# Vector-engine signalling on `lo_made` for feed-forward weight pieces whose low half is completed by DMA

A Trainium2 kernel in raw Bass, reviewed for correctness before it was run.

## The reference

~~~python
import jax, jax.numpy as jnp
from jax import lax
import numpy as np
D_MODEL = 2048
BATCH = 1
SEQ = 256
DEPTH = 2
MIX_WIDTH = D_MODEL
HEAD_DIM = 128
ATTN_WIDTH = MIX_WIDTH // 2
N_HEADS = ATTN_WIDTH // HEAD_DIM
POOL_WIDTH = MIX_WIDTH - ATTN_WIDTH
POOL_WINDOWS = (2, 4, 8, 16)
N_POOL_GROUPS = len(POOL_WINDOWS)
POOL_GROUP = POOL_WIDTH // N_POOL_GROUPS
IN_WIDTH = 3 * ATTN_WIDTH + POOL_WIDTH
DILATED_CONFIGS = ((128, 1), (512, 4), (2048, 16))
Q_BLOCK = 64
ROPE_DIM = HEAD_DIM // 4
ROPE_THETA = 500000.0
D_FF = 4 * D_MODEL
EPS = 1e-6
NEG_BIG = -1e30
kernel_name = "hybrid_dilated_attn_multiscale_pool_encoder"
def rms_norm(x, g):
    xf = x.astype(jnp.float32)
    y = xf * lax.rsqrt(jnp.mean(xf * xf, axis=-1, keepdims=True) + EPS)
    return (y * g.astype(jnp.float32)).astype(x.dtype)
def partial_rope(x, positions):
    half = ROPE_DIM // 2
    inv_freq = jnp.power(ROPE_THETA, -jnp.arange(0, ROPE_DIM, 2, dtype=jnp.float32) / ROPE_DIM)
    ang = positions.astype(jnp.float32)[..., None] * inv_freq
    cos = jnp.cos(ang)[:, :, None, :]
    sin = jnp.sin(ang)[:, :, None, :]
    xr = x[..., :ROPE_DIM].astype(jnp.float32)
    x1, x2 = xr[..., :half], xr[..., half:]
    rot = jnp.concatenate([x1 * cos - x2 * sin, x2 * cos + x1 * sin], axis=-1)
    return jnp.concatenate([rot.astype(x.dtype), x[..., ROPE_DIM:]], axis=-1)
def dilated_window_attention(q, k, v, window, dilation):
    B, S, H, Dh = q.shape
    half = window // (2 * dilation)
    L = S // dilation
    nb = -(-L // Q_BLOCK)
    Lp = nb * Q_BLOCK
    kw = Q_BLOCK + 2 * half
    def to_sub(t):
        t = t.reshape(B, L, dilation, H, Dh).transpose(0, 2, 3, 1, 4)
        return jnp.pad(t, ((0, 0), (0, 0), (0, 0), (0, Lp - L), (0, 0)))
    qs, ks, vs = to_sub(q), to_sub(k), to_sub(v)
    qb = qs.reshape(B, dilation, H, nb, Q_BLOCK, Dh) * (Dh ** -0.5)
    pad = ((0, 0), (0, 0), (0, 0), (half, half), (0, 0))
    idx = jnp.arange(nb)[:, None] * Q_BLOCK + jnp.arange(kw)[None, :]
    kb = jnp.take(jnp.pad(ks, pad), idx, axis=3)
    vb = jnp.take(jnp.pad(vs, pad), idx, axis=3)
    s = jnp.einsum('brhnqd,brhnkd->brhnqk', qb, kb).astype(jnp.float32)
    key_pos = idx - half
    q_pos = jnp.arange(nb)[:, None] * Q_BLOCK + jnp.arange(Q_BLOCK)[None, :]
    rel = key_pos[:, None, :] - q_pos[:, :, None]
    valid = (jnp.abs(rel) <= half) & (key_pos[:, None, :] >= 0) & (key_pos[:, None, :] < L)
    s = jnp.where(valid, s, NEG_BIG)
    m = jnp.max(s, axis=-1, keepdims=True)
    p = jnp.exp(s - m)
    den = jnp.sum(p, axis=-1, keepdims=True)
    o = jnp.einsum('brhnqk,brhnkd->brhnqd', p.astype(vb.dtype), vb).astype(jnp.float32) / den
    lse = (m + jnp.log(den))[..., 0]
    o = o.reshape(B, dilation, H, Lp, Dh)[:, :, :, :L].transpose(0, 3, 1, 2, 4).reshape(B, S, H, Dh)
    lse = lse.reshape(B, dilation, H, Lp)[:, :, :, :L].transpose(0, 3, 1, 2).reshape(B, S, H)
    return o, lse
def dilated_mixture_attention(q, k, v):
    outs, lses = [], []
    for window, dilation in DILATED_CONFIGS:
        o, lse = dilated_window_attention(q, k, v, window, dilation)
        outs.append(o)
        lses.append(lse)
    w = jax.nn.softmax(jnp.stack(lses, axis=0), axis=0)
    out = jnp.sum(w[..., None] * jnp.stack(outs, axis=0), axis=0)
    return out.astype(q.dtype)
def multiscale_pool(u, w_pool, pool_scale):
    B, S, _ = u.shape
    uf = u.reshape(B, S, N_POOL_GROUPS, POOL_GROUP).astype(jnp.float32)
    c = jnp.pad(jnp.cumsum(uf, axis=1), ((0, 0), (1, 0), (0, 0), (0, 0)))
    pos = jnp.arange(S)
    outs = []
    for g, win in enumerate(POOL_WINDOWS):
        lo = jnp.clip(pos - win // 2, 0, S)
        hi = jnp.clip(pos + win // 2, 0, S)
        cnt = (hi - lo).astype(jnp.float32)[None, :, None]
        mean = (c[:, hi, g] - c[:, lo, g]) / cnt
        outs.append(mean - uf[:, :, g])
    pooled = jnp.stack(outs, axis=2).astype(u.dtype)
    y = jnp.einsum('bsgc,gcd->bsgd', pooled, w_pool)
    return y.reshape(B, S, POOL_WIDTH) * pool_scale
def hybrid_layer(x, positions, g_mix_pre, w_in, g_attn_out, w_pool, pool_scale, g_pool_out,
                 w_out, g_mix_post, g_ffn_pre, w_up, w_down, g_ffn_post):
    B, S, _ = x.shape
    h = rms_norm(x, g_mix_pre)
    proj = h @ w_in
    q = proj[..., :ATTN_WIDTH].reshape(B, S, N_HEADS, HEAD_DIM)
    k = proj[..., ATTN_WIDTH:2 * ATTN_WIDTH].reshape(B, S, N_HEADS, HEAD_DIM)
    v = proj[..., 2 * ATTN_WIDTH:3 * ATTN_WIDTH].reshape(B, S, N_HEADS, HEAD_DIM)
    u = proj[..., 3 * ATTN_WIDTH:]
    q = partial_rope(q, positions)
    k = partial_rope(k, positions)
    attn = dilated_mixture_attention(q, k, v).reshape(B, S, ATTN_WIDTH)
    pool = multiscale_pool(u, w_pool, pool_scale)
    mixed = jnp.concatenate([rms_norm(attn, g_attn_out), rms_norm(pool, g_pool_out)], axis=-1) @ w_out
    x = x + rms_norm(mixed, g_mix_post)
    f = jnp.square(jax.nn.relu(rms_norm(x, g_ffn_pre) @ w_up)) @ w_down
    return x + rms_norm(f, g_ffn_post)
def setup_inputs(seed: int = 0) -> dict:
    key = jax.random.key(seed)
    ks = jax.random.split(key, 16)
    f32 = jnp.float32
    def gain(k, n):
        return 1.0 + 0.05 * jax.random.normal(k, (DEPTH, n), f32)
    x = jax.random.normal(ks[0], (BATCH, SEQ, D_MODEL), f32)
    positions = jnp.broadcast_to(jnp.arange(SEQ, dtype=jnp.int32), (BATCH, SEQ))
    return {
        "x": x,
        "positions": positions,
        "g_mix_pre": gain(ks[1], D_MODEL),
        "w_in": jax.random.normal(ks[2], (DEPTH, D_MODEL, IN_WIDTH), f32) * D_MODEL ** -0.5,
        "g_attn_out": gain(ks[3], ATTN_WIDTH),
        "w_pool": jax.random.normal(ks[4], (DEPTH, N_POOL_GROUPS, POOL_GROUP, POOL_GROUP), f32) * POOL_GROUP ** -0.5,
        "pool_scale": 1.0 + 0.1 * jax.random.normal(ks[5], (DEPTH, POOL_WIDTH), f32),
        "g_pool_out": gain(ks[6], POOL_WIDTH),
        "w_out": jax.random.normal(ks[7], (DEPTH, MIX_WIDTH, D_MODEL), f32) * MIX_WIDTH ** -0.5,
        "g_mix_post": gain(ks[8], D_MODEL),
        "g_ffn_pre": gain(ks[9], D_MODEL),
        "w_up": jax.random.normal(ks[10], (DEPTH, D_MODEL, D_FF), f32) * D_MODEL ** -0.5,
        "w_down": jax.random.normal(ks[11], (DEPTH, D_FF, D_MODEL), f32) * D_FF ** -0.5,
        "g_ffn_post": gain(ks[12], D_MODEL),
    }
def reference(x, positions, g_mix_pre, w_in, g_attn_out, w_pool, pool_scale, g_pool_out,
              w_out, g_mix_post, g_ffn_pre, w_up, w_down, g_ffn_post):
    for l in range(DEPTH):
        x = hybrid_layer(x, positions, g_mix_pre[l], w_in[l], g_attn_out[l], w_pool[l],
                         pool_scale[l], g_pool_out[l], w_out[l], g_mix_post[l], g_ffn_pre[l],
                         w_up[l], w_down[l], g_ffn_post[l])
    return x
_drawn_inputs = setup_inputs
def setup_inputs(seed=0):
    import zlib
    import numpy as np
    out = dict(_drawn_inputs(seed))
    spreads = {}
    factors = {}
    for name, (base, spread) in spreads.items():
        noise = np.random.default_rng([zlib.crc32(name.encode()), seed]).standard_normal(out[name].shape)
        drawn = base * np.exp(spread * noise) if base else spread * noise
        out[name] = __import__('jax').numpy.asarray(drawn.astype(out[name].dtype))
    for name, factor in factors.items():
        out[name] = (out[name] * factor).astype(out[name].dtype)
    return out
~~~

## The kernel before

This version failed with a semaphore race:

~~~text
SemaphoreRace: DVE (I-7650) increments semaphore 117:lo_made from 205 to 206 and is not ordered after SP (I-8788)'s wait for it >= 205, which can be met by DVE (I-7632) (incremented it to 205) and also by this update: on hardware the wait may pass after either.
~~~

Parts that the change does not touch are left out, as marked.

~~~python
import numpy as np
import concourse.bass as bass
from concourse import mybir
F32 = mybir.dt.float32
F32R = mybir.dt.float32r
I32 = mybir.dt.int32
ALU = mybir.AluOpType
ACT = mybir.ActivationFunctionType
AX = mybir.AxisListType
P = 128
D = 2048
SEQ = 256
DEPTH = 2
T = SEQ // P
HALF_W = D // 2
HEADS = HALF_W // 128
WINDOWS = (2, 4, 8, 16)
GROUP = HALF_W // len(WINDOWS)
D_FF = 4 * D
ROPE = 32
THETA = 500000.0
EPS = 1e-6
NEG_BIG = -1e30
CH = 512
KT = D // P
PAIRS = 4
FF_GROUPS = D_FF // D
UNITS_A = 8
CHUNKS = D // CH
HU_B1 = 2 * UNITS_A
HU_B2 = HU_B1 + CHUNKS
HU_F = HU_B2 + CHUNKS
HU_GROUP = 4 * CHUNKS
HU_LAYER = HU_F + FF_GROUPS * HU_GROUP
ACC_B1 = UNITS_A
ACC_B2 = ACC_B1 + CHUNKS
ACC_F = ACC_B2 + CHUNKS
ACC_LAYER = ACC_F + FF_GROUPS * 2 * CHUNKS
TB_Y = 4
TB_QK = 6
TB_H2 = 14
TB_F = 18
TB_LAYER = TB_F + FF_GROUPS * CHUNKS
XG_Y = 8
XG_O = 12
XG_H2 = 16
XG_LAYER = 24
SQ_Y = 8
SQ_B2 = 10
SQ_H2 = 18
SQ_F = 26
SQ_LAYER = 34
RS_X1, RS_P, RS_A, RS_POST1, RS_X2, RS_POST2 = 0, 2, 3, 4, 6, 8
RS_LAYER = 10
COL_X1, COL_P, COL_A, COL_POST1, COL_X2, COL_POST2 = 0, 2, 4, 6, 8, 10
G_MIX, G_FFN, G_ATTN, G_POOL, G_LAYER = 0, 16, 32, 40, 48
Y_ORDER = [(0, 0), (1, 0), (0, 1), (1, 1)]
def mix_order(t, c):
    return 4 * (c // 2) + 2 * t + c % 2
def ff_order(t, c):
    return 2 * c + t
BAND = P + max(WINDOWS) // 2
BAND_AT = SEQ - BAND
RING = 2 * PAIRS
RAW = PAIRS
XG_SLOTS = 2
T_INIT = 2 * CHUNKS
def trunc_bits(v, bits):
    m, e = np.frexp(v)
    return float(np.ldexp(np.trunc(np.ldexp(m, bits)), int(e) - bits))
def build(nc, x_in, positions, g_mix_pre, w_in, g_attn_out, w_pool, pool_scale, g_pool_out,
          w_out, g_mix_post, g_ffn_pre, w_up, w_down, g_ffn_post, out):
    top = [((nc.sbuf_base + 31) // 32) * 32]
    def region(nbytes):
        at = top[0]
        top[0] += (nbytes + 31) // 32 * 32
        assert top[0] <= nc.sbuf_usable_end, top[0]
        return at
    def at(name, shape, dtype, offset):
        return nc.alloc_sbuf_tensor_at(name, shape, dtype, offset=offset)
    def own(name, shape, dtype=F32):
        return at(name, shape, dtype, region(4 * int(np.prod(shape[1:]))))
    x = own("x", [P, T, D])
    raw = own("raw", [P, RAW, 2 * CH])
    w_hi = own("w_hi", [P, RING, 2 * CH], F32R)
    w_lo = own("w_lo", [P, RING, 2 * CH], F32R)
    r_h = region(2 * 4 * KT * SEQ)
    h_hi = at("h_hi", [P, KT, SEQ], F32R, r_h)
    h_lo = at("h_lo", [P, KT, SEQ], F32R, r_h + 4 * KT * SEQ)
    qk_t = at("qk_t", [P, 2, 2 * SEQ], F32, r_h)
    probs = at("probs", [P, 2, T, SEQ], F32, r_h + 4096)
    probs_t = at("probs_t", [P, 2, T, SEQ], F32, r_h + 8192)
    o_sq = at("o_sq", [P, 2 * SEQ], F32, r_h + 12288)
    o_sqsum = at("o_sqsum", [P, 2 * SEQ], F32, r_h + 14336)
    r_f = region(2 * 4 * KT * SEQ)
    f_hi = at("f_hi", [P, KT, SEQ], F32R, r_f)
    f_lo = at("f_lo", [P, KT, SEQ], F32R, r_f + 4 * KT * SEQ)
    w_pool_s = at("w_pool_s", [P, len(WINDOWS) * 2, GROUP], F32, r_f)
    scale_row = at("scale_row", [P, HALF_W], F32, r_f + 4 * KT * SEQ)
    r_acc = region(4 * T * D)
    acc = at("acc", [P, T, D], F32, r_acc)
    pooled_t = at("pooled_t", [P, 2 * len(WINDOWS), SEQ], F32, r_acc)
    tmp_i = at("tmp_i", [P, T, SEQ], I32, r_acc)
    tmp = [at(f"tmp{n}", [P, T, SEQ], F32, r_acc + 2048 * (n + 1)) for n in range(3)]
    r_qkv = region(4 * 6 * T * CH)
    assert r_qkv == r_acc + 4 * T * D
    proj = at("proj", [P, UNITS_A, T, CH], F32, r_acc + 4 * D)
    y = at("y", [P, 2, T, CH], F32, r_acc + 4 * D)
    junk = at("junk", [P, CH], F32, r_qkv + 4 * T * CH)
    junk_y = at("junk_y", [P, 2, CH], F32, r_acc)
    act_f = at("act_f", [P, T, CH], F32, r_qkv)
    post_row = own("post_row", [P, D])
    r_xg = region(4 * XG_SLOTS * CH)
    xg = at("xg", [P, XG_SLOTS, CH], F32, r_xg)
    rope_tmp = at("rope_tmp", [P, 4, 4, 4, ROPE // 2], F32, r_xg)
    ident = own("ident", [P, P])
    bias = own("bias", [P, T, SEQ])
    band = own("band", [P, len(WINDOWS), T, BAND])
    rows_mix = at("rows_mix", [2 * KT, P], F32, r_f)
    rows_others = at("rows_others", [4 * KT, P], F32, r_f + 4 * P)
    gains_d = own("gains_d", [P, 2, DEPTH + 1, KT])
    gains_half = own("gains_half", [P, 2, DEPTH + 1, KT // 2])
    gain = own("gain", [P, G_LAYER])
    cos_t = own("cos_t", [P, T, ROPE // 2])
    sin_t = own("sin_t", [P, T, ROPE // 2])
    pos_i = own("pos_i", [P, T], I32)
    ss_x = own("ss_x", [P, T, CHUNKS])
    ss_post = own("ss_post", [P, T, CHUNKS])
    ss_p = own("ss_p", [P, T])
    mean_sq = own("mean_sq", [P, 12])
    rstd = own("rstd", [P, 12])
    neg_max = own("neg_max", [P, HEADS, T])
    den = own("den", [P, HEADS, T])
    rden = own("rden", [P, HEADS, T])
    minus_half = own("minus_half", [P, 2])
    ones = own("ones", [P, 1])
    warm = own("warm", [P, 1])
    rt = [own(f"rt{n}", [P, T, ROPE // 2]) for n in range(6)]
    rt_i = own("rt_i", [P, T, ROPE // 2], I32)
    pos_f = own("pos_f", [P, T])
    freq = own("freq", [P, ROPE // 2])
    acc_bank = [nc.alloc_psum_tensor(f"acc_bank{t}", [P, CH], F32) for t in range(T)]
    t_bank = [nc.alloc_psum_tensor(f"t_bank{n}", [P, CH], F32) for n in range(2)]
    s_bank = [nc.alloc_psum_tensor(f"s_bank{n}", [P, CH], F32) for n in range(2)]
    o_bank = nc.alloc_psum_tensor("o_bank", [P, CH], F32)
    ssa_bank = nc.alloc_psum_tensor("ssa_bank", [P, CH], F32)
    sem = nc.alloc_semaphore
    gains_loaded, others_loaded, pos_loaded = (sem("gains_loaded"), sem("others_loaded"),
                                               sem("pos_loaded"))
    ones_made, warm_done = sem("ones_made"), sem("warm_done")
    x_loaded = [sem(f"x_loaded{n}") for n in range(3)]
    raw_loaded = [sem(f"raw_loaded{p}") for p in range(RAW)]
    pool_w_loaded, scale_loaded = sem("pool_w_loaded"), sem("scale_loaded")
    post_row_loaded = sem("post_row_loaded")
    stored = sem("stored")
    hi_made, lo_made, w_used = sem("hi_made"), sem("lo_made"), sem("w_used")
    acc_done = sem("acc_done")
    acc_free = [sem(f"acc_free{t}") for t in range(T)]
    tb_done = [sem(f"tb_done{n}") for n in range(2)]
    tb_free = [sem(f"tb_free{n}") for n in range(2)]
    x_ready, xg_ready = sem("x_ready"), sem("xg_ready")
    st_hi, st_lo = sem("st_hi"), sem("st_lo")
    sq_done, mean_ready, rstd_ready = sem("sq_done"), sem("mean_ready"), sem("rstd_ready")
    post_ready = sem("post_ready")
    f_ready, fhi_made, flo_made = sem("f_ready"), sem("fhi_made"), sem("flo_made")
    setup_done, gains_turned, gains_ready, gain_ready = (sem("setup_done"), sem("gains_turned"),
                                                         sem("gains_ready"), sem("gain_ready"))
    ident_made, table_step, band_ready, bias_ready = (sem("ident_made"), sem("table_step"),
                                                      sem("band_ready"), sem("bias_ready"))
    angle_ready, rope_table_ready = sem("angle_ready"), sem("rope_table_ready")
    pooled_done, pooled_ready, y_done, y_ready = (sem("pooled_done"), sem("pooled_ready"),
                                                  sem("y_done"), sem("y_ready"))
    rope_step = sem("rope_step")
    s_done, score_ready, max_ready = sem("s_done"), sem("score_ready"), sem("max_ready")
    exp_done, rden_ready, prob_ready = sem("exp_done"), sem("rden_ready"), sem("prob_ready")
    o_done, o_squared, o_summed = sem("o_done"), sem("o_squared"), sem("o_summed")
    ssa_done = sem("ssa_done")
    neg_made = sem("neg_made")
    lo_landed = [sem(f"lo_landed{n}") for n in range(4)]
    def h_cols(t):
        return slice(t * P, (t + 1) * P)
    def c_cols(c):
        return slice(c * CH, (c + 1) * CH)
    ld = bass.ds
    def f_out(dst, u, t):
        return dst[:, ld(u * 4, 4), h_cols(t)]
    def result_stands(eng, t, result, hu):
        if t == 0:
            eng.wait_ge(acc_done, result + 1)
        else:
            eng.wait_ge(w_used, RING + PAIRS * hu + PAIRS)
    def summed_unit(l, g, c):
        return (l * (FF_GROUPS - 2) + g - 1) * (CHUNKS - 1) + c - 1
    with nc.Block() as block:
        @block.sync
        def _(sp):
            sp.dma_start(rows_mix[:, :], g_mix_pre.rearrange("l (k p) -> (l k) p", p=P)
                         ).then_inc(gains_loaded, 16)
            x_rows = x_in[0].rearrange("(t p) d -> t p d", p=P)
            sp.dma_start(x[:, 0, 0:D // 2], x_rows[0][:, 0:D // 2]).then_inc(x_loaded[0], 16)
            def load_half(w, l, row, col, hu):
                for p in range(PAIRS):
                    sp.wait_ge(lo_made, hu * PAIRS + p + 1)
                    src = w[ld(l, 1), ld(row + p * 2 * P, 2 * P), ld(col, CH)]
                    sp.dma_start(raw[:, p, :].rearrange("p (k c) -> p k c", k=2),
                                 src.rearrange("a (k p) c -> p (a k) c", p=P)
                                 ).then_inc(raw_loaded[p], 16)
            def load_unit(w, l, row, col, hu):
                load_half(w, l, row, col, hu)
                load_half(w, l, row + HALF_W, col, hu + 1)
            def load_post_row(g, l):
                src = g[ld(l, 1), :].to_broadcast([P, D])
                sp.dma_start(post_row[:, :], src).then_inc(post_row_loaded, 16)
            def load_group(l, g):
                hu = l * HU_LAYER + HU_F + g * HU_GROUP
                with sp.Fori(0, CHUNKS) as u:
                    load_unit(w_up, l, 0, g * D + u * CH, hu + u * 2)
                with sp.Fori(0, CHUNKS) as c:
                    load_unit(w_down, l, g * D, c * CH, hu + 2 * CHUNKS + c * 2)
            with sp.Fori(0, DEPTH) as l:
                hu = l * HU_LAYER
                with sp.Fori(0, 2) as u:
                    load_unit(w_in, l, 0, 3 * HALF_W + u * CH, hu + u * 2)
                sp.wait_ge(acc_done, l * ACC_LAYER + 1)
                sp.dma_start(w_pool_s[:, :, :],
                             w_pool[ld(l, 1)].rearrange("a g (c p) d -> p (a g c) d", p=P)
                             ).then_inc(pool_w_loaded, 16)
                sp.dma_start(scale_row[:, :], pool_scale[ld(l, 1), :].to_broadcast([P, HALF_W])
                             ).then_inc(scale_loaded, 16)
                with sp.Fori(0, 6) as u:
                    load_unit(w_in, l, 0, u * CH, hu + 4 + u * 2)
                sp.wait_ge(post_ready, T_INIT + l * 4 * CHUNKS)
                load_post_row(g_mix_post, l)
                with sp.Fori(0, CHUNKS) as c:
                    load_half(w_out, l, HALF_W, c * CH, hu + HU_B1 + c)
                with sp.Fori(0, CHUNKS) as c:
                    load_half(w_out, l, 0, c * CH, hu + HU_B2 + c)
                with sp.Fori(0, FF_GROUPS - 1) as g:
                    load_group(l, g)
                sp.wait_ge(post_ready, T_INIT + l * 4 * CHUNKS + 2 * CHUNKS)
                load_post_row(g_ffn_post, l)
                load_group(l, FF_GROUPS - 1)
            out_rows = out[0].rearrange("(t p) d -> t p d", p=P)
            for t in range(T):
                for c in range(CHUNKS):
                    sp.wait_ge(x_ready, 16 * DEPTH + t * CHUNKS + c + 1)
                    sp.dma_start(out_rows[t][:, c_cols(c)], x[:, t, c_cols(c)]).then_inc(stored, 16)
            sp.wait_ge(stored, 16 * T * CHUNKS)
        @block.tensor
        def _(pe):
            def pair(t, p, hu, half, hi, lo, k0, bank, first, last, result):
                slot = half * PAIRS + p
                begin, end = first and p == 0, last and p == PAIRS - 1
                if begin:
                    pe.wait_ge(acc_free[t], result + 1)
                if t == 0:
                    pe.wait_ge(lo_made, hu * PAIRS + p + 1 + RAW)
                for k in range(2):
                    kt = k0 + 2 * p + k
                    xh, xl = hi[:, kt, h_cols(t)], lo[:, kt, h_cols(t)]
                    wh = w_hi[:, slot, c_cols(k)]
                    wl = w_lo[:, slot, c_cols(k)]
                    pe.matmul(bank[:, :], xh, wh, start=begin and k == 0, stop=False)
                    pe.matmul(bank[:, :], xh, wl, start=False, stop=False)
                    mm = pe.matmul(bank[:, :], xl, wh, start=False, stop=end and k == 1)
                if t == 1:
                    mm.then_inc(w_used, 1)
                elif end:
                    mm.then_inc(acc_done, 1)
            def lo_by_dma(l, g, c):
                def before(n, p):
                    if n < 2 and p % 2:
                        pe.wait_ge(lo_landed[2 * n + p // 2], 16 * summed_unit(l, g, c) + 16)
# ... lines 274 to 293 left out
            def h_first_unit(l, h):
# ... lines 295 to 302 left out
                return before
            pe.sem_inc(w_used, RING)
            for n in range(2):
                pe.sem_inc(acc_free[n], 1)
            pe.wait_ge(ident_made, 2)
            pe.wait_ge(gains_loaded, 16)
# ... lines 309 to 315 left out
            with pe.Fori(0, DEPTH) as l:
# ... lines 317 to 454 left out
                for c0 in range(0, CHUNKS, 2):
                    for t in range(T):
                        for c in (c0, c0 + 1):
                            for p in range(PAIRS):
# ... lines 459 to 465 left out
                                if (c, t, p) == (0, 0, 0):
                                    pe.wait_ge(o_summed, l * 4 + 4)
                                    for tt in range(T):
                                        for e in range(2):
                                            o = e * SEQ + tt * P
                                            mm = pe.matmul(ssa_bank[:, tt:tt + 1],
                                                           o_sqsum[:, o:o + P], ones[:, :],
                                                           start=e == 0, stop=e == 1)
                                    mm.then_inc(ssa_done, 1)
# ... lines 475 to 522 left out
        def _(act):
# ... lines 524 to 564 left out
            act.wait_ge(ones_made, 1)
            act.copy(warm[:, :], ones[:, :]).then_inc(warm_done, 1)
            x_rows = x_in[0].rearrange("(t p) d -> t p d", p=P)
            act.wait_ge(x_loaded[0], 16)
# ... lines 569 to 630 left out
                        h = 2 * c + e
                        act.wait_ge(max_ready, l * HEADS + h + 1)
                        for t in range(T):
                            ex = act.activation(probs[:, e, t, :], probs[:, e, t, :], ACT.Exp,
                                                bias=neg_max[:, h, t:t + 1],
                                                accum_out=den[:, h, t:t + 1])
                            ex.then_inc(exp_done, 1)
                take_proj(l, 7, 0)
                take_qk(0)
                split_hi(hu0 + 16, 0)
                exponentials(0)
                split_hi(hu0 + 17, 1, (0,))
                take_proj(l, 7, 1)
                def take_probs_t(c):
                    for e in range(2):
                        act.wait_ge(tb_done[e], l * TB_LAYER + TB_QK + 2 * c + 2)
                        act.copy(probs_t[:, e, :, :],
                                 t_bank[e][:, :].rearrange("p (k n) -> p k n", k=2)
                                 ).then_inc(tb_free[e], 1)
                def take_mix(t, c):
                    act.wait_ge(rstd_ready, T + l * RS_LAYER + RS_P + 1)
                    result_stands(act, t, a0 + ACC_B1 + c, hu0 + HU_B1 + c)
                    act.mul(acc[:, t, c_cols(c)], acc_bank[t][:, :],
                            rstd[:, COL_P + t:COL_P + t + 1]).then_inc(acc_free[t], 1)
                for c in range(CHUNKS):
                    hu = hu0 + HU_B1 + c
                    take_probs_t(c)
                    act.wait_ge(o_done, l * 4 + c + 1)
                    if c > 0:
                        act.wait_ge(o_summed, l * 4 + c)
                    act.activation(o_sq[:, :], o_bank[:, :], ACT.Square).then_inc(o_squared, 1)
                    if c + 1 < CHUNKS:
                        take_qk(c + 1)
                    if c > 0:
                        take_mix(1, c - 1)
                    stationary_hi(xg0 + XG_O + c, f_hi[:, 2 * c:2 * c + 2, :], c % 2, 2)
                    split_hi(hu + 1, 1 - c % 2, (1, 2, 3))
                    if c + 1 < CHUNKS:
                        exponentials(c + 1)
                    take_mix(0, c)
                    split_hi(hu + 2, c % 2, (0,))
                take_mix(1, CHUNKS - 1)
                split_hi(hu0 + HU_B2 + 1, 1, (1, 2, 3))
                def post_square(base, n, result, t, c):
                    act.wait_ge(acc_free[t], 1 + result + 1)
                    act.wait_ge(sq_done, l * SQ_LAYER + base + n)
                    act.activation(junk[:, :], acc[:, t, ld(c * CH, CH)], ACT.Square,
                                   accum_out=ss_post[:, t, ld(c, 1)]).then_inc(sq_done, 1)
                def mix_square(t, c):
                    post_square(SQ_B2, mix_order(t, c), a0 + ACC_B2 + c, t, c)
                mix_square(0, 0)
                mix_square(0, 1)
                split_hi(hu0 + HU_B2 + 2, 0)
                mix_square(1, 0)
                split_hi(hu0 + HU_B2 + 3, 1)
                mix_square(1, 1)
                hu_f = hu0 + HU_F
                mix_square(0, 2)
                mix_square(0, 3)
                split_hi(hu_f, 0)
                h_chunks(l, 1, (0, 1))
                mix_square(1, 2)
                h_chunks(l, 1, (2, 3))
                split_hi(hu_f + 1, 1, (0,))
                mix_square(1, 3)
                def activate(g, u, t):
                    act.wait_ge(rstd_ready, T + l * RS_LAYER + RS_X2 + t + 1)
                    result_stands(act, t, a0 + ACC_F + g * 8 + u,
                                  hu0 + HU_F + g * HU_GROUP + u * 2 + 1)
                    act.activation(act_f[:, t, :], acc_bank[t][:, :], ACT.Relu,
                                   scale=rstd[:, COL_X2 + t:COL_X2 + t + 1]
                                   ).then_inc(acc_free[t], 1)
                    act.wait_ge(acc_free[t], 1 + a0 + ACC_F + g * 8 + u + 1)
                    act.activation(act_f[:, t, :], act_f[:, t, :], ACT.Square
                                   ).then_inc(f_ready, 1)
                def f_chunk_hi(g, u, t):
                    act.wait_ge(tb_done[t], l * TB_LAYER + TB_F + g * 4 + u + 1)
                    act.copy(f_out(f_hi, u, t), t_bank[t][:, :].rearrange("p (k n) -> p k n", k=4)
                             ).then_inc(fhi_made, 1)
                def up_unit(g, u, hu):
                    activate(g, u, 0)
                    split_hi(hu + 2, 0)
                    f_chunk_hi(g, u, 0)
                    split_hi(hu + 3, 1, (0, 1, 2))
                    activate(g, u, 1)
                    split_hi(hu + 3, 1, (3,))
                    f_chunk_hi(g, u, 1)
                def group(g, first, last):
                    hu = hu0 + HU_F + g * HU_GROUP
                    if first:
                        h_first_unit(l, 1, hu)
                    with act.Fori(0, CHUNKS) as u:
                        up_unit(g, u, hu + u * 2)
                    if not last:
                        split = split_hi if first else split_hi_neg
                        with act.Fori(0, CHUNKS - 1) as c:
                            split(hu + 8 + c * 2 + 2, 0)
                            split(hu + 8 + c * 2 + 3, 1)
                        split_hi(hu + HU_GROUP, 0)
                        split_hi(hu + HU_GROUP + 1, 1)
                        return
                    r = a0 + ACC_F + g * 8 + CHUNKS
                    with act.Fori(0, CHUNKS - 1) as c:
                        post_square(SQ_F, c * 2, r + c, 0, c)
                        split_hi(hu + 8 + c * 2 + 2, 0)
                        split_hi(hu + 8 + c * 2 + 3, 1)
                        post_square(SQ_F, c * 2 + 1, r + c, 1, c)
                    c = CHUNKS - 1
                    post_square(SQ_F, 2 * c, r + c, 0, c)
                    with act.If(l < DEPTH - 1):
                        split_hi(hu + HU_GROUP, 0)
                        h_chunks(l + 1, 0, (0, 1))
                        h_chunks(l + 1, 0, (2, 3))
                        split_hi(hu + HU_GROUP + 1, 1, (0,))
                    post_square(SQ_F, 2 * c + 1, r + c, 1, c)
                    act.wait_ge(sq_done, (l + 1) * SQ_LAYER)
                group(0, True, False)
                with act.Fori(1, FF_GROUPS - 1) as g:
                    group(g, False, False)
                group(FF_GROUPS - 1, False, True)
        @block.vector
        def _(dve):
            def split_lo(hu, half, which=range(PAIRS)):
                for p in which:
                    dve.wait_ge(hi_made, hu * PAIRS + p + 1)
                    slot = half * PAIRS + p
                    dve.tensor_tensor(w_lo[:, slot, :], raw[:, p, :],
                                      w_hi[:, slot, :].bitcast(F32), ALU.subtract
                                      ).then_inc(lo_made, 1)
            def split_lo_even(l, g, c, hu, half):
                for p in range(PAIRS):
                    if p % 2 == 0:
                        split_lo(hu, half, (p,))
                    else:
                        dve.wait_ge(neg_made, 4 * summed_unit(l, g, c) + 2 * half + p // 2 + 1)
                        dve.sem_inc(lo_made, 1)
            def scaled(i, slot, bank, g, k):
                dve.wait_ge(st_lo, i + 1)
                dve.tensor_tensor(
                    xg[:, slot, :].rearrange("p (k n) -> p k n", k=k),
                    bank[:, :].rearrange("p (k n) -> p k n", k=k),
                    gain[:, g:g + k, None].to_broadcast([P, k, CH // k]), ALU.mult
                    ).then_inc(xg_ready, 1)
            def mean(col, src):
                dve.tensor_scalar(src, src, 1.0 / D, EPS, ALU.mult, ALU.add,
                                  accum_out=mean_sq[:, col:col + 1]).then_inc(mean_ready, 1)
            def add_posts(l, h, which):
                for i in which:
                    t, c = i // CHUNKS, i % CHUNKS
                    col = (COL_POST2, COL_POST1)[h] + t
                    dve.wait_ge(rstd_ready, l * RS_LAYER + h * (RS_POST1 + T) + t + 1)
                    dve.wait_ge(post_ready, l * 4 * CHUNKS + h * (2 * CHUNKS)
                                + (ff_order, mix_order)[h](t, c) + 1)
                    dve.scalar_tensor_tensor(x[:, t, c_cols(c)], acc[:, t, c_cols(c)],
                                             rstd[:, col:col + 1], x[:, t, c_cols(c)],
                                             ALU.mult, ALU.add).then_inc(x_ready, 1)
            def h_chunks(l, h, which):
                for i in which:
                    dve.wait_ge(tb_done[i % 2], l * TB_LAYER + (0, TB_H2)[h] + i // 2 + 1)
                    scaled(l * XG_LAYER + (0, XG_H2)[h] + i, i % 2, t_bank[i % 2],
                           (G_MIX, G_FFN)[h] + 4 * (i % CHUNKS), 4)
            def mean_x(l, h, t):
                dve.wait_ge(sq_done, l * SQ_LAYER + (0, SQ_H2)[h] + 4 + 4 * t)
                mean((COL_X1, COL_X2)[h] + t, ss_x[:, t, :])
            def h_first_unit(l, h, hu):
                add_posts(l, h, (4, 5))
                split_lo(hu + 1, 1, (2, 3))
                mean_x(l, h, 0)
                h_chunks(l, h, (4, 5))
                add_posts(l, h, (6, 7))
                h_chunks(l, h, (6, 7))
            dve.sem_inc(lo_made, RAW)
            dve.sem_inc(flo_made, T)
            dve.memset(ones[:, :], 1.0).then_inc(ones_made, 1)
            dve.memset(rstd[:, :], 1.0).then_inc(setup_done, 1)
            dve.memset(acc[:, 1, :], 0.0).then_inc(setup_done, 1)
            dve.memset(gains_d[:, :, DEPTH, :], 0.0).then_inc(setup_done, 1)
            dve.memset(gains_half[:, :, DEPTH, :], 0.0).then_inc(setup_done, 1)
            dve.wait_ge(gains_turned, 1)
            dve.tensor_copy(gain[:, G_MIX:G_MIX + KT], s_bank[0][:, 0:KT]).then_inc(gain_ready, 1)
            dve.tensor_copy(gains_d[:, 0, 0:DEPTH, :],
                            s_bank[0][:, 0:2 * KT].rearrange("p (l k) -> p l k", l=DEPTH)
                            ).then_inc(gains_ready, 1)
            dve.wait_ge(x_loaded[0], 16)
            dve.sem_inc(x_ready, 2)
            dve.wait_ge(gain_ready, 1)
            h_chunks(0, 0, (0, 1))
            split_lo(0, 0, (0, 1))
            dve.wait_ge(x_loaded[1], 16)
            dve.sem_inc(x_ready, 2)
            h_chunks(0, 0, (2, 3))
            split_lo(0, 0, (2, 3))
            dve.wait_ge(gains_turned, 2)
            half = KT // 2
            for at_col, n, src in ((G_FFN, KT, 0), (G_ATTN, half, 2 * KT), (G_POOL, half, 3 * KT)):
                dve.tensor_copy(gain[:, at_col:at_col + n], s_bank[1][:, src:src + n]
                                ).then_inc(gain_ready, 1)
            dve.tensor_copy(gains_d[:, 1, 0:DEPTH, :],
                            s_bank[1][:, 0:2 * KT].rearrange("p (l k) -> p l k", l=DEPTH)
                            ).then_inc(gains_ready, 1)
            for n in range(2):
                src = s_bank[1][:, (2 + n) * KT:(3 + n) * KT]
                dve.tensor_copy(gains_half[:, n, 0:DEPTH, :],
                                src.rearrange("p (l k) -> p l k", l=DEPTH)).then_inc(gains_ready, 1)
            split_lo(1, 1, (0, 1))
            dve.wait_ge(gain_ready, 4)
            dve.wait_ge(gains_ready, 4)
            dve.wait_ge(setup_done, 4)
            dve.wait_ge(x_loaded[2], 16)
            with dve.Fori(0, DEPTH) as l:
                hu0 = l * HU_LAYER
                a0 = l * ACC_LAYER
                xg0 = l * XG_LAYER
                h_first_unit(l, 0, hu0)
                split_lo(hu0 + 2, 0)
                mean_x(l, 0, 1)
                split_lo(hu0 + 3, 1)
                with dve.Fori(1, 6) as u:
                    split_lo(hu0 + u * 2 + 2, 0)
                    split_lo(hu0 + u * 2 + 3, 1)
                dve.wait_ge(rope_table_ready, 2)
                dve.wait_ge(st_lo, xg0 + XG_Y + XG_SLOTS)
                hr = ROPE // 2
                for t in range(T):
                    dve.wait_ge(acc_free[t], 1 + a0 + 6)
                    qk = proj[:, 2:6, t, :].rearrange("p u (h d) -> p u h d", d=P)
                    x1, x2 = qk[:, :, :, 0:hr], qk[:, :, :, hr:ROPE]
                    cs = cos_t[:, t, None, None, :].to_broadcast([P, 4, 4, hr])
                    sn = sin_t[:, t, None, None, :].to_broadcast([P, 4, 4, hr])
                    step = l * 12 + t * 6
                    if t:
                        dve.wait_ge(rope_step, step)
                    for n, (a, b) in enumerate(((x1, cs), (x2, sn), (x2, cs), (x1, sn))):
                        dve.tensor_tensor(rope_tmp[:, n], a, b, ALU.mult).then_inc(rope_step, 1)
                    dve.wait_ge(rope_step, step + 4)
                    dve.tensor_tensor(x1, rope_tmp[:, 0], rope_tmp[:, 1], ALU.subtract
                                      ).then_inc(rope_step, 1)
                    dve.tensor_tensor(x2, rope_tmp[:, 2], rope_tmp[:, 3], ALU.add
                                      ).then_inc(rope_step, 1)
                dve.wait_ge(rope_step, l * 12 + 12)
                def scale_pooled(g):
                    dve.wait_ge(y_done, l * 4 + g + 1)
                    row = scale_row[:, g * GROUP:(g + 1) * GROUP]
                    dve.tensor_tensor(y[:, g // 2, :, (g % 2) * GROUP:(g % 2 + 1) * GROUP],
                                      s_bank[g % 2][:, :].rearrange("p (t n) -> p t n", t=T),
                                      row[:, None, :].to_broadcast([P, T, GROUP]), ALU.mult
                                      ).then_inc(y_ready, 1)
                dve.wait_ge(scale_loaded, l * 16 + 16)
                split_lo(hu0 + 14, 0, (0, 1))
                scale_pooled(0)
                scale_pooled(1)
                split_lo(hu0 + 14, 0, (2, 3))
                split_lo(hu0 + 15, 1, (0, 1))
                scale_pooled(2)
                scale_pooled(3)
                split_lo(hu0 + 15, 1, (2, 3))
                for i in range(4):
                    t, c = Y_ORDER[i]
                    dve.wait_ge(tb_done[i % 2], l * TB_LAYER + TB_Y + i // 2 + 1)
                    scaled(xg0 + XG_Y + i, i % 2, t_bank[i % 2], G_POOL + 4 * c, 4)
                for t in range(T):
                    dve.wait_ge(sq_done, l * SQ_LAYER + SQ_Y + t + 1)
                dve.tensor_scalar(mean_sq[:, COL_P:COL_P + 2], ss_p[:, :], 1.0 / HALF_W, EPS,
                                  ALU.mult, ALU.add).then_inc(mean_ready, 1)
                def masked_scores(c):
                    for e in range(2):
                        h = 2 * c + e
                        dve.wait_ge(s_done, l * HEADS + h + 1)
                        if c > 0:
                            dve.wait_ge(tb_done[e], l * TB_LAYER + TB_QK + 2 * c)
                        dve.scalar_tensor_tensor(
# ... lines 902 to 1044 left out
        def _(pool):
# ... lines 1046 to 1076 left out
            def post_gain(l, h, t, c):
# ... lines 1078 to 1080 left out
                pool.tensor_tensor(part, part, post_row[:, c_cols(c)], ALU.mult
                                   ).then_inc(post_ready, 1)
            pool.sem_inc(st_lo, XG_SLOTS)
            pool.sem_inc(rstd_ready, T)
            pool.sem_inc(post_ready, T_INIT)
            pool.memset(ident[:, :], 0.0).then_inc(ident_made, 1)
            pool.memset(minus_half[:, :], -0.5).then_inc(table_step, 1)
# ... lines 1088 to 1145 left out
            def bias_table():
# ... lines 1147 to 1163 left out
                for n in (2, 3):
                    step(pool.tensor_scalar(m, c, float(n), float(np.log(n)), ALU.is_equal,
                                            ALU.mult))
                    step(pool.tensor_tensor(b, b, m, ALU.add))
                pool.sem_inc(bias_ready, 1)
            def band_table():
                eye = tmp[0][:, :, 0:BAND]
# ... lines 1171 to 1174 left out
                for n, w in enumerate(WINDOWS):
# ... lines 1176 to 1181 left out
                    for jt in range(T):
# ... lines 1183 to 1189 left out
                        step(pool.tensor_tensor(b, b, eye[:, jt, :], ALU.subtract))
                pool.sem_inc(band_ready, 1)
            h_chunks(0, 0, range(4))
            with pool.Fori(0, DEPTH) as l:
# ... lines 1194 to 1232 left out
_INS = ("x", "positions", "g_mix_pre", "w_in", "g_attn_out", "w_pool", "pool_scale", "g_pool_out",
        "w_out", "g_mix_post", "g_ffn_pre", "w_up", "w_down", "g_ffn_post")
def kernel(**inputs):
# ... lines 1236 to 1239 left out
    for name in _INS:
        a = np.ascontiguousarray(inputs[name])
        arrays[f"in_{name}"] = a
        args.append(nc.dram_tensor(f"in_{name}", a.shape, mybir.dt.from_np(a.dtype),
                                   kind="ExternalInput").ap())
    out = nc.dram_tensor("out", (1, SEQ, D), F32, kind="ExternalOutput").ap()
# ... lines 1246 to 1249 left out
~~~

## The change

In the summed feed-forward units, the vector engine computes the low part only of even-numbered weight pairs. For odd pairs it only reports on `lo_made` that the raw buffer has been consumed, once `neg_made` says so. The change issues that report from a small vector instruction, a one-column copy into a new scratch tile `seen`. The increment then fires on completion, behind the preceding `tensor_tensor`, so `lo_made` climbs in order for the sync and tensor engines that wait on it.

~~~diff
--- before.py
+++ after.py
@@ -134,8 +134,9 @@
     rden = own("rden", [P, HEADS, T])
     minus_half = own("minus_half", [P, 2])
     ones = own("ones", [P, 1])
     warm = own("warm", [P, 1])
+    seen = own("seen", [P, 1])
     rt = [own(f"rt{n}", [P, T, ROPE // 2]) for n in range(6)]
     rt_i = own("rt_i", [P, T, ROPE // 2], I32)
     pos_f = own("pos_f", [P, T])
     freq = own("freq", [P, ROPE // 2])
@@ -762,9 +763,9 @@
                     if p % 2 == 0:
                         split_lo(hu, half, (p,))
                     else:
                         dve.wait_ge(neg_made, 4 * summed_unit(l, g, c) + 2 * half + p // 2 + 1)
-                        dve.sem_inc(lo_made, 1)
+                        dve.tensor_copy(seen[:, :], ones[:, :]).then_inc(lo_made, 1)
             def scaled(i, slot, bank, g, k):
                 dve.wait_ge(st_lo, i + 1)
                 dve.tensor_tensor(
                     xg[:, slot, :].rearrange("p (k n) -> p k n", k=k),
~~~

## The check

The check is the build for the chip, then a run in the instruction-level simulator with its race detector on. The run must end, and the outputs must be finite and agree with the reference within bounds. The ways it can end:

A. it passes
B. a data race: two accesses to the same memory (SBUF, PSUM or DRAM) that nothing orders, a PSUM bank conflict among them
C. a semaphore race: a wait that different increments can meet, or an increment or clear that is not ordered with a wait and can change what the wait sees
D. deadlock or hang: instructions wait on each other for ever, whether the build finds the cycle, the simulator stops, or the run times out
E. NaN or inf turns up in an output or on the way
F. wrong values: finite, but they differ from the reference by more than the check allows
G. a read of memory that was never written or still holds another tile's data, or an access out of bounds
H. the build refuses the kernel: no space, an operand or instruction that the hardware rules do not allow, or a check of the builder such as low-precision accumulation
I. the chip stops the program with an error

## The review, before the run

**Old fault.** `lo_made` starts at RAW = 4, so pair (hu, p) takes it to 4·hu + p + 5. The reported values 205 and 206 are (50, 0) and (50, 1). Half-unit 50 is HU_F 24 + HU_GROUP 16 + 8 + 2, the first summed unit. The sequencer's `sem_inc` could overtake the subtract still running for p = 0. Now `dve.tensor_copy(seen[:, :], ones[:, :]).then_inc(lo_made, 1)` goes through the same in-order engine as that subtract. Ordinary `split_lo` already increments `lo_made` from consecutive engine instructions against per-value waits. The reported semaphore race should be closed.

**Counts.** There is still one increment per pair and four per half. SP's `hu * PAIRS + p + 1` and PE's `hu * PAIRS + p + 1 + RAW` are unchanged. For the first unit `neg_made` is waited at 1, 2, 3, 4, and then from 4·summed_unit. No new blocking edge appears, so a deadlock is unlikely.

**Read of `ones`.** It is written once by `dve.memset(ones[:, :], 1.0).then_inc(ones_made, 1)`. ACT waits on `ones_made` before its later work, and DVE later waits on ACT's `hi_made`. The read is initialised and ordered.

**Legality and space.** This is an fp32 [128, 1] SBUF-to-SBUF copy with both operands starting at partition 0. `seen` costs 32 bytes per partition. The `own` and `region` calls add up to about 226,560 bytes above the base, and `region` asserts the limit. Refusal would need almost no slack to have been left.

**Write of `seen`.** Every odd pair of every half writes the same [P, 1] bytes, and nothing reads them. What orders one write after the previous one?

- (50, 1) to (50, 3): between them DVE waits on `hi_made` for p = 2 and `neg_made` for p = 3.
  - Both trace back to raw loads of hu = 50. SP's load of (50, 3) waits `lo_made` >= 204, which is (49, 3). The copy for (50, 1) makes 206, so that chain does not include it.
  - Ring reuse through `w_used` concerns the unit before, so it does not include it either.
- (50, 3) to (51, 1): load (51, 1) waits for 206, which is the copy of (50, 1). The copy of (50, 3) makes 208 and is not covered.
- Across units, reuse of the ring slot through PE's t = 1 pass does cover the earlier writes. Within a unit nothing does.

Only DVE program order remains. DVE never waits on `lo_made` itself in the code shown.

The rest of the kernel treats program order on ACT and on DVE as insufficient. ACT's `post_square` waits `sq_done` before rewriting the unread `junk`. It waits `sq_done` again at the layer's end, before the next layer's `proj` overwrites `junk`. DVE waits `rope_step` before reusing `rope_tmp`. The Trainium skill's VectorE page says the drain after each op is not a data-visibility fence. It demonstrates that for read-after-write. Here it is write-after-write, with a subtract in between and identical values, so the chip's result would be harmless. A detector that works on semaphore order would still report two unordered writes. Distinct scratch columns, or a wait on `lo_made` before each reuse, would remove it.

**Later risks.** The negation and accumulating-DMA code is only partly shown. `lo_landed` has four semaphores, each waited at 16·summed_unit + 16, which fits one DMA per slot and unit. The previous run stopped before exercising most of this, so a later fault there is possible. The arithmetic itself is not changed.

Least trusted: the repeated write of the single `seen` column, first at half-unit 50, p = 1 and p = 3. The remaining doubt is whether the detector accepts two writes from the same engine in program order.

A 0.16, B 0.71, C 0.05, D 0.02, E 0.01, F 0.02, G 0.01, H 0.02, I 0.00

Forecast: B

## The result

The version failed with a data race.

~~~text
RaceCondition: Single-core race (core 0)
WRITE(seen_100) without proper synchronization with prior op WRITE(seen_100) which is DVE instruction #352, but this WRITE is only synchronized with DVE instructions through #348.
Prior Instruction I-7651 : DVE TensorCopy wait:S[neg_made]>=R[DVE_tmp_7648] out=[dt.float32@seen_100_set:[[1, 128], [1, 1]]] in=[dt.float32@ones_98_set:[[1, 128], [1, 1]]]  update:S[lo_made]++1
Current Instruction I-7659 : DVE TensorCopy wait:S[neg_made]>=R[DVE_tmp_7656] out=[dt.float32@seen_100_set:[[1, 128], [1, 1]]] in=[dt.float32@ones_98_set:[[1, 128], [1, 1]]]  update:S[lo_made]++1
~~~

## The repair

A later version passed the same check. Against the failing version:

~~~diff
--- before.py
+++ after.py
@@ -129,19 +129,19 @@
     ss_p = own("ss_p", [P, T])
     mean_sq = own("mean_sq", [P, 12])
     rstd = own("rstd", [P, 12])
     neg_max = own("neg_max", [P, HEADS, T])
     den = own("den", [P, HEADS, T])
     rden = own("rden", [P, HEADS, T])
     minus_half = own("minus_half", [P, 2])
     ones = own("ones", [P, 1])
     warm = own("warm", [P, 1])
-    seen = own("seen", [P, 1])
+    seen = own("seen", [P, 4])
     rt = [own(f"rt{n}", [P, T, ROPE // 2]) for n in range(6)]
     rt_i = own("rt_i", [P, T, ROPE // 2], I32)
     pos_f = own("pos_f", [P, T])
     freq = own("freq", [P, ROPE // 2])
     acc_bank = [nc.alloc_psum_tensor(f"acc_bank{t}", [P, CH], F32) for t in range(T)]
     t_bank = [nc.alloc_psum_tensor(f"t_bank{n}", [P, CH], F32) for n in range(2)]
     s_bank = [nc.alloc_psum_tensor(f"s_bank{n}", [P, CH], F32) for n in range(2)]
     o_bank = nc.alloc_psum_tensor("o_bank", [P, CH], F32)
     ssa_bank = nc.alloc_psum_tensor("ssa_bank", [P, CH], F32)
@@ -758,19 +758,19 @@
                     dve.tensor_tensor(w_lo[:, slot, :], raw[:, p, :],
                                       w_hi[:, slot, :].bitcast(F32), ALU.subtract
                                       ).then_inc(lo_made, 1)
             def split_lo_even(l, g, c, hu, half):
                 for p in range(PAIRS):
                     if p % 2 == 0:
                         split_lo(hu, half, (p,))
                     else:
                         dve.wait_ge(neg_made, 4 * summed_unit(l, g, c) + 2 * half + p // 2 + 1)
-                        dve.tensor_copy(seen[:, :], ones[:, :]).then_inc(lo_made, 1)
+                        dve.tensor_copy(seen[:, 2 * half + p // 2:2 * half + p // 2 + 1], ones[:, :]).then_inc(lo_made, 1)
             def scaled(i, slot, bank, g, k):
                 dve.wait_ge(st_lo, i + 1)
                 dve.tensor_tensor(
                     xg[:, slot, :].rearrange("p (k n) -> p k n", k=k),
                     bank[:, :].rearrange("p (k n) -> p k n", k=k),
                     gain[:, g:g + k, None].to_broadcast([P, k, CH // k]), ALU.mult
                     ).then_inc(xg_ready, 1)
             def mean(col, src):
                 dve.tensor_scalar(src, src, 1.0 / D, EPS, ALU.mult, ALU.add,
~~~

## Which parts matter

Each of these was run through the same check:

- only the part of the repair at lines 138 to 138 (from `seen = own("seen", [P, 1])`) of the failing version: was refused by the build ("AssertionError: tensor_copy free size mismatch: AP[0] has 4 elements per partition, AP[1] has 1 elements per partition /   line 752, in build: @block.vector /   line 1042, in _: group(g, False, False)")
- only the part of the repair at lines 767 to 767 (from `dve.tensor_copy(seen[:, :], ones[:, :]).then_inc(lo_made, 1)`) of the failing version: was refused by the build ("IndexError: slice (Some(1), Some(2), None) for dimension 1 is out of range [0, 1] for [128, 1] /   line 752, in build: @block.vector /   line 1042, in _: group(g, False, False)")

## Why

**The fault.** The new instruction has two effects: it raises `lo_made`, and it writes SBUF.

`dve.tensor_copy(seen[:, :], ones[:, :]).then_inc(lo_made, 1)` runs for p = 1 and p = 3 of every half handled by `split_lo_even`. Every run writes the same column, because the tile is `seen = own("seen", [P, 1])`. The old `dve.sem_inc(lo_made, 1)` wrote no memory, so this hazard arrived with the change.

**Why nothing orders the writes.** `lo_made` starts at 4, so pair (hu, p) raises it to 4·hu + p + 5. In the shown code the vector engine never waits on `lo_made`. Inside `split_lo_even` it waits on `hi_made` and `neg_made` alone, so a copy's completion can return to it there only through the stages behind those two. SP waits `sp.wait_ge(lo_made, hu * PAIRS + p + 1)`, which is the value made by (hu − 1, p), and then loads the raw piece. The stages that raise `hi_made` and `neg_made` are taken to follow that load; the lines that raise them are left out.

For half-unit 50:

- The copy at (50, 1) makes 206.
- Before the copy at (50, 3), the vector engine waits on `hi_made` for p = 2 and `neg_made` for p = 3. The loads behind them required 203 and 204, so 206 is not covered.
- The copy at (50, 3) makes 208. Before the copy at (51, 1), the loads involved required 205 and 206, so 208 is not covered.

Each copy is thus unordered with the one just before it in the same unit. Only program order on the vector engine stands between them, and the detector does not accept that.

The message says the same: the prior write is "DVE instruction #352", while the current one "is only synchronized with DVE instructions through #348". Both instructions are DVE TensorCopy from `ones` to the same address of `seen`. By the code's order the first such pair is p = 1 and p = 3 of one half. The message names no half or trip.

**What the repair does.** It widens the tile to `[P, 4]` and writes column `2 * half + p // 2`. The columns are 0 and 1 for half 0, and 2 and 3 for half 1. The four copies of a unit now touch different bytes.

A column comes round again only in a later unit, and by then the chain reaches far enough. The load of (hu + 2, 0) requires 4·hu + 9. That value is above the 4·hu + 6 and 4·hu + 8 made by the copies of half hu. The same shift covers half hu + 1.

**Which lines matter.** Both changed lines are needed. With the wider tile alone, the build refused the copy as 4 elements against 1. With the sliced copy alone, it refused the slice (1, 2) of a one-column tile. These refusals show that the lines depend on each other; they do not test the race separately. The repair contains no other lines.

**Cure or silence.** The repair really does remove the overlapping unordered writes. The bytes carry no information, however: `seen` is a new name that only this copy uses, and every copy writes 1.0. The output cannot depend on their order. No new wait was needed.

**Not settled.** Fewer columns, or a `lo_made` wait before each reuse, are not run. The earlier semaphore race is not reported for either later version. The failing one stopped at the data race; the repaired one passes, which supports the choice of an engine instruction as the signal.

## On a chip

No harm is to be expected on a chip: by the code, both writes put the same 1.0 into a tile that nothing reads, so any order leaves the same bytes. The Trainium skill's VectorE page warns that the drain between vector ops is not a visibility fence, but its measurements are of read-after-write, which does not occur on `seen`. No chip run is shown.

## The review in hindsight

The review was right in both letter and cause. The deciding step was to treat the signalling instruction as a memory write and ask "What orders one write after the previous one?" It then worked out the `lo_made` values: 206 made by (50, 1) against the 204 that SP required before loading (50, 3). It also noted that the vector engine never waits on `lo_made` in the code shown, which left only program order. It took the kernel's own habit of waiting before it rewrites the unread `junk` as evidence that program order would not be accepted.

One sentence is too broad: "Within a unit nothing does." The review itself had found that the load of (51, 1) requires 206, the value made by the copy at (50, 1). The writes at (50, 1) and (51, 1) are therefore ordered, if `neg_made` follows that load. Consecutive writes within a unit are the unordered ones. This does not touch the verdict.

Its proposed remedy of distinct scratch columns is the one that passed. Its other remedy, a wait on `lo_made` before each reuse, is not run.

## What to carry to other kernels

When a bare semaphore increment is replaced by a small engine instruction that carries it, the dummy output becomes a buffer of its own and needs the same ordering check as any other. Work out which earlier write the current instruction's waits prove complete, and do not count program order on the vector engine as proof for the race detector. If consecutive writes are not covered, rotate through enough scratch slots that the existing wait chain covers each reuse. Change the tile's shape and the slice together, since the build refused either alone.
